# A change to a kernel

A Trainium2 kernel in raw Bass. Each change is traced through the code before it is run; then its result is given, and at the end why.

## The inputs

From the reference program:

~~~python
D_MODEL = 1024
BATCH = 1
SEQ = 512
DEPTH = 1
D_MIX = D_MODEL
HEAD_DIM = 64
ATTN_WIDTH = D_MIX // 2
CONV_WIDTH = D_MIX - ATTN_WIDTH
N_HEADS = ATTN_WIDTH // HEAD_DIM
N_KV_HEADS = 2
GQA_GROUP = N_HEADS // N_KV_HEADS
KV_WIDTH = N_KV_HEADS * HEAD_DIM
N_CONV_GROUPS = CONV_WIDTH // HEAD_DIM
WINDOW = 128
CONV_K = 3
IN_WIDTH = ATTN_WIDTH + 2 * KV_WIDTH + 3 * CONV_WIDTH
N_KEYS = 128
N_EXPERTS = N_KEYS * N_KEYS
PEER_HEADS = 8
PEER_TOPK = 16
D_KEY = 256
D_HALF = D_KEY // 2
PEER_CHUNK = 128
EPS = 1e-6
NEG = -1e30
DEPTH_2 = 2
N_MIXERS = 2
MLA_HEADS = 8
MLA_Q_LORA = 256
MLA_KV_LORA = 256
MLA_NOPE = 128
MLA_ROPE = 64
MLA_V = 128
ROPE_THETA = 10000.0
Q_BLOCK = 128
HGRN_HEADS = 8
HGRN_DK = D_MODEL // HGRN_HEADS
HGRN_DV = D_MODEL // HGRN_HEADS
HGRN_CHUNK = 64
D_FF = ((8 * D_MODEL // 3 + 255) // 256) * 256
D_PLE = 256
LN_EPS = 1e-5
RMS_EPS = 1e-6
DEEPNORM_ALPHA = (2 * DEPTH_2) ** 0.25
DEEPNORM_BETA = (8 * DEPTH_2) ** -0.25
_drawn_inputs = setup_inputs
def setup_inputs(seed=0):
    out = dict(first_inputs(seed))
    for name, value in second_inputs(seed + 1).items():
        if name != "x":
            out[name + "_2"] = value
    return out
def setup_inputs(seed=0):
    import zlib
    import numpy as np
    out = dict(_drawn_inputs(seed))
    spreads = {}
    factors = {'norm1_g': 3.454,
     'b_in': 3.007,
     'attn_sinks': 8.0,
     'attn_out_g': 5.021,
     'conv_out_g': 5.349,
     'b_out': 4.044,
     'norm2_g': 4.016,
     'final_g': 3.237,
     'mla_q_norm_2': 8.0,
     'mla_kv_norm_2': 8.0,
     'hgrn_lb_logits_2': 8.0,
     'hgrn_out_norm_2': 5.839}
    for name, (base, spread) in spreads.items():
        noise = np.random.default_rng([zlib.crc32(name.encode()), seed]).standard_normal(out[name].shape)
        drawn = base * np.exp(spread * noise) if base else spread * noise
        out[name] = __import__('jax').numpy.asarray(drawn.astype(out[name].dtype))
    for name, factor in factors.items():
        out[name] = (out[name] * factor).astype(out[name].dtype)
    return out
~~~

## The kernel

This version passes the check below. Parts that the changes do not touch are left out, as marked.

~~~python
import numpy as np
import concourse.bass as bass
from concourse import mybir
from contextlib import ExitStack
F32 = mybir.dt.float32
F32R = mybir.dt.float32r
U32 = mybir.dt.uint32
I32 = mybir.dt.int32
ALU = mybir.AluOpType
ACT = mybir.ActivationFunctionType
AX = mybir.AxisListType.X
PLANES = 74
P = 128
T = 512
D = 1024
KC = D // P
TB = T // P
RING = 4
SPLIT = 2
BLOCKS = 8
HEADS = 8
HD = 64
NKEY = 128
TOPK = 16
EARLY = 18
TURNING = 2
AMONG = 32
EXP_AT = 14
DENSE = (1, 2, 3)
ROUTES = (1, 2, 0, 3)
# ... lines 31 to 36 stand in the diff
    return 0.27 if i <= 80 else (1.0 if i < 89 else 0.42) if i < 129 else 2.45 if 132 <= i < 138 else 0.3
def deal_routes():
    dealt = [[] for _ in range(len(DENSE) * AMONG)]
    slot, spent = 0, 0.0
    for tb in ROUTES[1:]:
        for i in range(ROUTE_STEPS):
            if tb == 0 and i == 132 and slot < AMONG or spent >= (3.4 if slot < AMONG else 2.5):
                slot, spent = max(slot + 1, AMONG if tb == 0 and i >= 132 else 0), 0.0
            dealt[slot].append((tb, i))
            spent += route_cost(i)
    return dealt
ROUTE_AT = deal_routes()
def last_slot(tb):
    return max(s for s, steps in enumerate(ROUTE_AT) if (tb, ROUTE_STEPS - 1) in steps)
EXP_SLOTS = {tb: min(s for s, steps in enumerate(ROUTE_AT) if (tb, 129) in steps) for tb in ROUTES[1:]}
ROW_PLANES = (48, 54, 58, 0, 4, 8, 12, 40, 44)
ROWS = len(ROW_PLANES)
def place_rows():
    down = UP_SLOTS
    free = [last_slot(0) + 3, last_slot(0) + 4, last_slot(3) + 3] + [down + 1] * 6
    rows, slot = [], free[0]
    while slot < down - 1:
        b = min(range(3), key=lambda a: free[a])
        slot = max(slot, free[b])
        if slot >= down - 1:
            break
        dot = slot + 2
        if dot >= down - 3:
            dot = max(down + 1, rows[-1][2] + 1)
        add = dot + (1 if dot < down else 2)
        rows.append((slot, b, dot, add))
        free[b] = add + 1
        slot += 1
    left = P - len(rows)
    order = [3, 4, 5, 6, 7, 8, 0, 1, 2]
    for k in range(left):
        dot = max(down + 7 + (NKEY - 10) * k // left, rows[-1][2] + 1)
        b = order[k % ROWS]
        slot = max(free[b], dot - 6)
        rows.append((slot, b, dot, dot + 2))
        free[b] = dot + 3
        assert slot + 2 <= dot and dot < down + NKEY
    return rows
ROWS_AT = place_rows()
USES = [sum(r[1] == ROWS_AT[n][1] for r in ROWS_AT[:n + 1]) for n in range(P)]
USED_BY = [max([m + 1 for m in range(n) if ROWS_AT[m][1] == ROWS_AT[n][1]], default=0) for n in range(P)]
def rows_at(slot, what):
    return [n for n in range(P) if ROWS_AT[n][what] == slot]
GATHER, DOT, ADD = 0, 2, 3
def tile_at(slot):
    phase = min(slot // AMONG, len(DENSE))
    return EARLY + (TURNING + AMONG) * phase + (TURNING if phase < len(DENSE) else 0) + slot - AMONG * phase
# ... lines 89 to 95 left out
PARTS = [("w_in", 19), ("w_out", 8), ("w_query", 16), ("keys", 2), ("up", NKEY), ("down", NKEY)]
# ... lines 97 to 106 left out
PRODUCTS = [("w_in", 19), ("w_out", 8), ("w_query", 16), ("keys", 16), ("up", NKEY)]
# ... lines 108 to 132 left out
PARTS_AT = dict(mixed=(32, 36), norm1=(0, 8), mix=(0, 8), norm2=(0, 8), x_mla=(0, 8),
# ... lines 134 to 149 left out
def build(nc, stream, ada_w, x_in, params, positions, expert_rows, ple_in, out, gate_map, gelu_map):
    with ExitStack() as ctx:
        def sb(name, shape, dt=F32):
            return ctx.enter_context(nc.sbuf_tensor(name, shape, dt))
        def sem(name):
            return ctx.enter_context(nc.semaphore(name))
# ... lines 156 to 164 left out
        parts = {name: [overlay(f"{name}_{side}", first, n, F32R) for side, first in zip(("hi", "lo"), PARTS_AT[name])]
# ... lines 166 to 168 left out
        A = sb("A", [P, PLANES, T])
# ... lines 170 to 192 left out
        hi_ready = sem("hi_ready")
        lo_ready = sem("lo_ready")
        tiles_started = sem("tiles_started")
        product_ready = sem("product_ready")
        bank_free = sem("bank_free")
        consts_ready = sem("consts_ready")
        pool_step = sem("pool_step")
        dve_step = sem("dve_step")
        silu_ready = sem("silu_ready")
        lb_in = sem("lb_in")
        lb_exp = sem("lb_exp")
        ada_loaded = [sem(f"ada_loaded{i}") for i in range(6)]
        ada_used = sem("ada_used")
        ada_sums = sem("ada_sums")
        ada_ready = sem("ada_ready")
        sq_ready = sem("sq_ready")
        sq_used = sem("sq_used")
        root_ready = sem("root_ready")
        rstd_ready = sem("rstd_ready")
        spread_ready = sem("spread_ready")
        rstd_spread = sem("rstd_spread")
        scaled_ready = sem("scaled_ready")
        h_ready = sem("h_ready")
        residual_ready = sem("residual_ready")
        mean_ready = sem("mean_ready")
        total_ready = sem("total_ready")
        squares_added = sem("squares_added")
        centered_ready = sem("centered_ready")
        shifted_ready = sem("shifted_ready")
        v_turned = sem("v_turned")
        v_taken = sem("v_taken")
        scores_ready = sem("scores_ready")
        shift_ready = sem("shift_ready")
        exp_ready = sem("exp_ready")
        sink_ready = sem("sink_ready")
        probs_ready = sem("probs_ready")
        pt_ready = sem("pt_ready")
        pt_taken = sem("pt_taken")
        o_ready = sem("o_ready")
        o_taken = sem("o_taken")
        conv_ready = sem("conv_ready")
        gate_in = sem("gate_in")
        gate_exp = sem("gate_exp")
        route_ready = sem("route_ready")
        route_turned = sem("route_turned")
        route_taken = sem("route_taken")
# ... lines 239 to 245 stand in the diff
        rows_loaded = [sem(f"rows_loaded{i}") for i in range(ROWS)]
        tokens_ready = sem("tokens_ready")
        tokens_taken = sem("tokens_taken")
        dots_ready = sem("dots_ready")
        gelu_ready = sem("gelu_ready")
        share_ready = sem("share_ready")
        row_used = sem("row_used")
        acc_taken = sem("acc_taken")
        out_turned = sem("out_turned")
        half_ready = sem("half_ready")
        hot2_begun = sem("hot2_begun")
        hot2_ready = sem("hot2_ready")
        rest_begun = sem("rest_begun")
        mixed_ready = sem("mixed_ready")
        mixed_hi = sem("mixed_hi")
        mixed_lo = sem("mixed_lo")
        sums_ready = sem("sums_ready")
        ones_ready = sem("ones_ready")
        rope_in = sem("rope_in")
        rope_out = sem("rope_out")
        rope_ready = sem("rope_ready")
        ff_ready = sem("ff_ready")
        p_loaded = sem("p_loaded")
        forget_in = sem("forget_in")
        log_ready = sem("log_ready")
        cum_ready = sem("cum_ready")
        decay_in = sem("decay_in")
        decay_ready = sem("decay_ready")
        khat_ready = sem("khat_ready")
        kt_ready = sem("kt_ready")
        kt_taken = sem("kt_taken")
        vt_ready = sem("vt_ready")
        vt_taken = sem("vt_taken")
        out_gate_ready = sem("out_gate_ready")
        hsq_ready = sem("hsq_ready")
        hsum_ready = sem("hsum_ready")
        hroot_ready = sem("hroot_ready")
        hrstd_ready = sem("hrstd_ready")
        gap_ready = sem("gap_ready")
        gap_exp = sem("gap_exp")
        level_ready = sem("level_ready")
        pair_ready = sem("pair_ready")
        masked_ready = sem("masked_ready")
        intra_ready = sem("intra_ready")
        intra_taken = sem("intra_taken")
        delta_ready = sem("delta_ready")
# ... lines 292 to 332 left out
        UR, GR = 16, 24
        gate_ring = A[:, GR:GR + 8, :].rearrange("p (h x) t -> p h (x t)", h=2)[:, :, 0:4 * DN]\
            .rearrange("p h (b n) -> p h b n", b=2 * len(DENSE))
        accf = A[:, 64:74, :].rearrange("p a t -> p (a t)")
        staging = [A[:, first:first + 16, :].rearrange("p a t -> p (a t)").rearrange("p (i t) -> p i t", i=NKEY)
# ... lines 338 to 344 left out
        dense = slice(T - DN, T)
# ... lines 346 to 371 left out
        def hi(name, j):
            return parts[name][0][:, j, :]
        def lo(name, j):
            return parts[name][1][:, j, :]
        NORM = {}
        NORM.update(norm1=(68, 72), heads=(68, 16), norm2=(68, 72), final=(68, 72),
                    cq=(68, 72), ckv=(68, 73), mix0=(68, 72), ffn0=(68, 72), mix1=(68, 72),
                    ffn1=(68, 72))
# ... lines 380 to 422 left out
        def fill_groups(u, half):
            n0 = FILL_FIRST + sum(a + b for a, b in FILL[:u]) + half * FILL[u][0]
            return n0, n0 + FILL[u][half]
        def fill_done(u, half):
            n0, n1 = fill_groups(u, half)
            return range(QKV + n0 // KC, QKV + n1 // KC)
        @block.tensor
        def _(pe):
# ... lines 431 to 451 left out
            def by_token(tiles, operand, kb, p0, first=lambda j: None):
                pe.wait_ge(bank_free, 2 + p0)
                for k in range(kb):
                    wh, wl = tile_in(FIRST[tiles] + k)
                    pe.wait_ge(lo_ready, SPL[operand] + k + 1)
                    for j in range(2 * TB):
                        r, f = slice(j // 2 * P, j // 2 * P + P), slice(j % 2 * 4, j % 2 * 4 + 4)
# ... lines 459 to 550 left out
            def spread_rstd(name):
                pe.wait_ge(rstd_ready, NUMBER[name] + 1)
                for tb in range(TB):
                    row = slice(32 * tb, 32 * tb + 1)
# ... lines 555 to 588 left out
            def win_scores(u):
# ... lines 590 to 593 left out
                for g in range(4):
                    h = kv * 4 + WIN_ORDER[g]
                    r = slice(64 * (h % 2), 64 * (h % 2) + 64)
# ... lines 597 to 604 left out
            for tb in range(TB):
                r = slice(tb * P, (tb + 1) * P)
# ... lines 607 to 708 left out
            for phase in range(len(DENSE)):
                if phase == 0:
                    expert_up(done, EARLY)
                    done += EARLY
                pe.wait_ge(route_ready, ROUTES_BEFORE[phase])
# ... lines 714 to 718 left out
                with pe.Fori(0, AMONG // 2) as i:
                    for s in range(2):
                        for k in range(KC):
                            up_step(done, i, s, k)
                            if k % 2:
                                at = k // 2
                                if at == 0:
                                    pe.wait_ge(hot2_ready, i * 2 + phase * AMONG + s + 1)
                                    pe.wait_ge(gate_bank_free, i * 2 + phase * AMONG + s + 1)
                                pe.wait_ge(onehot_ready, i * 8 + phase * P + s * 4 + at + 1)
                                mm(ps_gates[:, s, at, :], hot2[s][:, at, :], hot1[:, at, :], start=True, stop=True)\
                                    .then_inc(onehot_free, 1)
                done += AMONG
            expert_up(done, NKEY - done)
            pe.wait_ge(bank_free, 2 + PROD["up"] + NKEY)
            pe.wait_ge(gate_bank_free, 2 + DN // 4)
            pe.wait_ge(route_taken, len(DENSE))
            def expert_down(n0, i=0):
                for s in range(4):
# ... lines 738 to 741 left out
                    for b, bank in enumerate(DOWN_BANKS):
                        for half in range(2):
                            d = slice(4 * half, 4 * half + 4)
                            begun, last = three(ps[:, bank + half, :],
                                                tuple(part("mixed", s)[:, b * P:(b + 1) * P] for part in (hi, lo)),
                                                tuple(w[:, d, :].rearrange("p b t -> p (b t)") for w in (wh, wl)),
                                                n == 0, n == NKEY - 1)
                            if b == 0 and half == 0:
                                begun.then_inc(tiles_started, 1)
                        if n == NKEY - 1:
                            last.then_inc(sums_ready, 1)
            expert_down(0)
            with pe.Fori(0, NKEY // 4 - 2) as i:
                expert_down(4, i)
            expert_down(NKEY - 4)
            pe.wait_ge(sums_ready, len(DENSE))
# ... lines 758 to 833 left out
            def mla_scores(m):
# ... lines 835 to 839 left out
                for g in range(2):
# ... lines 841 to 843 left out
                    r = slice(64 * g, 64 * g + 64)
# ... lines 845 to 847 left out
            def mla_between(m, half):
                for i in unit_products(m)[half:half + 1]:
                    qk(i)
                for q, k0, k1 in MLA_TAIL.get(m, ())[half:half + 1]:
# ... lines 852 to 923 left out
            def hgrn_turn(bank, src):
                for tb in range(TB):
                    r = slice(tb * P, (tb + 1) * P)
                    last = nc.tensor.transpose(ps[:, bank, r], src[:, r], ident[:])
                return last
            def hgrn_pairs(h, lv):
# ... lines 930 to 937 left out
                for tb in range(TB):
                    r = slice(tb * P, (tb + 1) * P)
                    last = mm(ps[:, 6 + u % 2, r], k_ap[:, r], q_ap[:, r], start=True, stop=True)
                last.then_inc(pair_ready, 1)
            def hgrn_delta(h, odd):
                if h:
                    pe.wait_ge(state_ready, (NCH - 1) * h)
                for c in range(odd, NCH - 1, 2):
                    r = slice(64 * odd, 64 * odd + 64)
                    w = slice((c // 2) * P, (c // 2) * P + P)
                    last = mm(ps[:, 3 + 2 * odd, w], A[r, HKT, w], A[r, HV + h % 2, w], start=True, stop=True)
                last.then_inc(delta_ready, 1)
            def hgrn_out(h):
# ... lines 951 to 953 left out
                for tb in range(TB):
                    r = slice(tb * P, (tb + 1) * P)
                    mm(ps[:, 4, r], two(HV, h)[:, r], two(HMASK, h)[:, r], start=tb == 0, stop=False,
                       skip_group_check=True)
                for c in range(1, NCH):
                    pe.wait_ge(state_ready, (NCH - 1) * h + c)
                    r = slice(c * CH, (c + 1) * CH)
# ... lines 961 to 1026 left out
        def _(act):
# ... lines 1028 to 1060 left out
            act.sem_inc(gate_bank_free, 2)
# ... lines 1062 to 1136 left out
                if u == UNITS - 2:
                    act.wait_ge(o_taken, TB)
                    head_squares(0, HEADS_EARLY)
                if u == UNITS - 1:
                    g = NUMBER["heads"]
                    fn(early_root[:, g:g + 1], ones[:, 0:1], ACT.Sqrt)
                    head_squares(HEADS_EARLY, HEADS_EARLY + 1)
            attention(0, UNITS, win_exps, win_turned, win_out, win_extra, win_values, win_early)
            act.wait_ge(o_taken, UNITS)
            head_squares(HEADS_EARLY + 1, KC)
            root("heads", HD, 1e-6)
            high("mix", lambda j: plane(MIX + j),
                 lambda j: act.wait_ge(scaled_ready, SCALED["heads"] + j + 1))
            g = NUMBER["norm2"]
            fn(early_root[:, g:g + 1], ones[:, 0:1], ACT.Sqrt)
            for j in range(KC):
                take("w_out", j, plane(PQ + j), ACT.Identity, bias=col("b_out", j))
                if j >= 4:
                    act.wait_ge(sq_used, NSQ["norm2"] + j - 3)
                act.wait_ge(residual_ready, RES["w_out"] + j + 1)
                fn(plane(NORM["norm2"][0] + j % 4), X[:, j, :], ACT.Square).then_inc(sq_ready, 1)
            root("norm2", D, 1e-6)
            act.wait_ge(ada_ready, 5)
            for j in range(KC):
                act.wait_ge(scaled_ready, SCALED["norm2"] + j + 1)
                fn(plane(TMPH + j), plane(TMPH + j), ACT.Identity, bias=ada_col(SHIFT2, j)).then_inc(shifted_ready, 1)
            high("norm2", lambda j: plane(TMPH + j), lambda j: act.wait_ge(shifted_ready, KC + j + 1))
            act.wait_ge(tokens_ready, 1)
            fn(tokens, ps[:, 4:6, :].rearrange("p a t -> p (a t)"), ACT.Copy).then_inc(tokens_taken, 1)
            for j in range(16):
                if j < KC:
                    act.wait_ge(lo_ready, SPL["norm2"] + j + 1)
                take("w_query", j, plane(STAGE + j))
            for t in range(2):
                for tb in range(TB):
                    for f in range(2):
                        take("keys", t * 8 + tb * 2 + f, plane(SCORES + 4 * tb + 2 * t + f))
            def gelu_one(n0, s, i=0, waits=True):
                n, p = n0 + s, PROD["up"] + n0 + s
                if waits:
                    act.wait_ge(gelu_stored[s], i * 16 + 16 * (n // 2))
                act.wait_ge(product_ready, i * 2 + p + 1)
                fn(gelu_out_[:, s, :], ps[:, p % 2, 0:DN], ACT.Gelu).then_inc(bank_free, 1)
                act.wait_ge(bank_free, i * 2 + 2 + p + 1)
                act.dma_start(gelu_map[bass.ds(i * 2 + n, 1)].rearrange("i j t -> j i t"),
                              gelu_out_[:, s:s + 1, :]).then_inc(gelu_stored[s], 16)
# ... lines 1183 to 1195 stand in the diff
                fn(g_ap, g_ap, ACT.Exp).then_inc(gate_exp, 1)
            def hot_rows(phase, b):
                for k in range(4):
                    last = fn(hot2[b % 2][:, k, :], iota[:], ACT.Abs, scale=-1.0, bias=turned[:, 1, 4 * b + k:4 * b + k + 1])
                last.then_inc(hot2_begun, 1)
                act.wait_ge(hot2_begun, phase * AMONG + b + 1)
                fn(hot2[b % 2], hot2[b % 2], ACT.Relu, scale=-1.0, bias=ones[:, 0:1]).then_inc(hot2_ready, 1)
            def weigh(n):
                act.wait_ge(dots_ready, n + 1)
                fn(shares[:, n:n + 1], dots[:, n:n + 1], ACT.Gelu).then_inc(gelu_ready, 1)
                act.wait_ge(gelu_ready, n + 1)
                fn(shares[:, n:n + 1], shares[:, n:n + 1], ACT.Copy, scale=gates[:, n:n + 1]).then_inc(share_ready, 1)
            ps_gates = ps[:, 6:8, :].rearrange("p b (t i) -> p b i t", t=4)
            for k in range(EARLY):
                gelu_one(k // 2 * 2, k % 2, waits=k >= 2)
                if k == EXP_AT:
                    exp_gates(0)
            done = EARLY
            for phase in range(len(DENSE)):
                act.wait_ge(route_turned, phase + 1)
                fn(turned, ps[:, 2, 0:3 * P].rearrange("p (a t) -> p a t", a=3), ACT.Copy).then_inc(route_taken, 1)
                if phase == 0:
                    act.wait_ge(bank_free, 2 + PROD["keys"] + 16)
                act.wait_ge(route_taken, phase + 1)
                for b in range(2):
                    hot_rows(phase, b)
                gelu_out(done)
                done += TURNING
                for b in range(AMONG):
# ... lines 1225 to 1232 stand in the diff
                    if b + 2 < AMONG:
                        hot_rows(phase, b + 2)
                    gelu_one(done + b // 2 * 2, b % 2)
                    for i, tb in enumerate(ROUTES):
                        if i and EXP_SLOTS[tb] == slot:
# ... lines 1238 to 1248 stand in the diff
                act.dma_start(A[:, UR + m % 8:UR + m % 8 + 1, 0:DN], gelu_map[m:m + 1].rearrange("i j t -> j i t"))\
                    .then_inc(ring_loaded[m % 8], 16)
            def high_mixed(n):
                act.wait_ge(mixed_ready, n + 1)
                if n >= 4:
                    act.wait_ge(tiles_started, FIRST["down"] + n - 2)
                fn(hi("mixed", n % 4)[:, 0:DN], A[:, UR + n % 8, 0:DN], ACT.Copy).then_inc(mixed_hi, 1)
                if 4 <= n < NKEY - 4:
# ... lines 1257 to 1262 stand in the diff
                act.wait_ge(tiles_started, n - SPLIT + 2)
                for half, ready in ((0, half_ready), (1, whi_ready)):
                    b = slice(4 * half, 4 * half + 4)
                    fn(whi[n % SPLIT][:, b, :], ring[n % RING][:, b, :], ACT.Copy).then_inc(ready, 1)
            for k in range(TAIL):
# ... lines 1268 to 1283 stand in the diff
                if m + 2 < NKEY:
                    high_weights(FIRST["down"] + m + 2)
                if m + 4 < NKEY:
                    high_mixed(m + 4)
                if m == POS_AT:
                    act.wait_ge(route_ready, 4)
                    act.dma_start(plane(POS).bitcast(I32), positions).then_inc(pos_loaded, 16)
                if m == SIN_AT:
                    act.wait_ge(rope_in, 1)
                    fn(plane(SIN), plane(SIN), ACT.Sin)
                    fn(plane(COS), plane(COS), ACT.Sin).then_inc(rope_out, 1)
                for n in rows_at(UP_SLOTS + m - 1, DOT):
                    weigh(n)
            for n in rows_at(UP_SLOTS + NKEY - 1, DOT):
                weigh(n)
            for b in range(TB):
                if b == 0:
                    act.wait_ge(row_used, P)
                else:
                    act.wait_ge(sums_ready, b)
                bank = DOWN_BANKS[b - 1] if b else 4
                fn(A[:, SUM_PLANES[b]:SUM_PLANES[b] + 2, :], ps[:, bank:bank + 2, :], ACT.Copy).then_inc(acc_taken, 1)
            norm("final", lambda j: X[:, j, :], lambda j: act.wait_ge(residual_ready, RES["peer"] + j + 1), D, 1e-6)
            high("x_mla", lambda j: X[:, j, :], lambda j: act.wait_ge(scaled_ready, SCALED["final"] + j + 1))
            def latent(j):
                return plane(DOWN + j)
            def latent_ready(j):
                act.wait_ge(bank_free, 2 + PROD["dqkv"] + j + 1)
            take("dqkv", 0, latent(0))
            take("dqkv", 1, latent(1))
            squares("ckv", latent, latent_ready)
            take("dqkv", 2, latent(2))
            root("ckv", 256, 1e-6)
            take("dqkv", 3, latent(3))
            squares("cq", lambda j: latent(2 + j), lambda j: latent_ready(2 + j))
            take("dqkv", 4, latent(4))
            root("cq", 256, 1e-6)
            high("ckv", lambda j: plane(CKN + j), lambda j: act.wait_ge(scaled_ready, SCALED["ckv"] + j + 1))
            take("dqkv", 5, latent(5))
            high("cq", lambda j: plane(CQN + j), lambda j: act.wait_ge(scaled_ready, SCALED["cq"] + j + 1))
            def take_values(name, at, first):
                for j in range(2 * TB):
                    act.wait_ge(product_ready, PROD[name] + at + j + 1)
                    fn(A[:, first + 4 * (j % 2):first + 4 * (j % 2) + 4, j // 2 * P:j // 2 * P + P],
                       ps[:, j, :].rearrange("p (h e) -> p h e", h=4), ACT.Copy).then_inc(bank_free, 1)
            take_values("uv", 0, VM)
            def take_qk(i):
# ... lines 1331 to 1376 left out
            def ffn_and_ple(f):
# ... lines 1378 to 1380 left out
                with act.Fori(0, FF // 2) as i:
                    for j in range(2):
# ... lines 1383 to 1388 left out
                        fn(parts[f"ff{f}"][0][:, bass.ds(i * 2 + j, 1), :], gated[:, j:j + 1, :], ACT.Copy)\
# ... lines 1390 to 1475 left out
        def _(dve):
# ... lines 1477 to 1540 left out
            def ada_accumulate(g, k0=0, k1=4):
                part, half = divmod(g, 2)
# ... lines 1543 to 1546 left out
                for k in range(k0, k1):
                    dve.wait_ge(*ada_signal(g, k))
                    c = 4 * half + k
# ... lines 1550 to 1737 left out
                    own.do(v.tensor_tensor(pick, pick, best_ff[:, :, f, :].unsqueeze(2).broadcast_to([P, 8, TOPK, TOPK]),
                                           ALU.mult))
                else:
                    own.do(v.tensor_reduce(routed[:, f, :], pick3, AX, ALU.add))
            def finish_route(tb, k):
                g_ap = (gates if tb == 0 else routed[:, 2, :]).rearrange("p (h k) -> p h k", h=8)
                own.wait()
                if k == 0:
                    v.tensor_tensor(g_ap, top, top[:, :, 0:1].broadcast_to([P, 8, TOPK]), ALU.subtract)\
                        .then_inc(gate_in, 1)
                elif k == 1:
                    own.do(v.tensor_scalar(hi_i, top_i, 4, None, ALU.logical_shift_right))
                    own.do(v.tensor_scalar(lo_i, top_i, 15, None, ALU.bitwise_and))
                elif k == 2:
                    own.do(v.tensor_copy(place1, hi_i))
                    own.do(v.tensor_copy(place2, lo_i))
                elif k < 9:
                    look_up(tb, (k - 3) // 3, (k - 3) % 3)
                elif k == 9 and tb == 0:
                    own.do(v.scalar_tensor_tensor(out=routed[:, 0, :], in0=routed[:, 0, :], scalar=float(NKEY),
                                                  in1=routed[:, 1, :], op0=ALU.mult, op1=ALU.add))
                elif k == 10 and tb == 0:
                    own.do(v.tensor_copy(index, routed[:, 0, :]))
                elif k == 11:
                    dve.wait_ge(gate_exp, ROUTES.index(tb) + 1)
                    own.do(v.tensor_reduce(total, g_ap, AX, ALU.add))
                elif k == 12:
                    own.do(v.reciprocal(total, total))
                elif k == 13:
                    v.tensor_tensor(g_ap, g_ap, total.unsqueeze(2).broadcast_to([P, 8, TOPK]), ALU.mult)\
                        .then_inc(route_ready, 1)
            def route_step(tb, i):
                if i < 80:
                    top_half(tb, i // 16, i % 16)
                elif i == 80:
                    own.wait()
                    own.do(v.tensor_copy(best_f, best_i))
                elif i < 129:
                    top_pair(tb, (i - 81) // 8, (i - 81) % 8)
                elif i < ROUTE_STEPS:
                    finish_route(tb, i - 129)
            def one_hot(phase, tok):
                dve.wait_ge(onehot_free, phase * P + tok + 1)
                t = slice(tok, tok + 1)
                v.tensor_scalar(hot1[:, tok % 4, :], grid, turned[:, 0, t], turned[:, 2, t], ALU.is_equal,
                                ALU.mult).then_inc(onehot_ready, 1)
            def mix(n):
# ... lines 1785 to 1791 stand in the diff
                dve.wait_ge(whi_ready, n + 1)
                b = slice(4, 8)
                v.tensor_tensor(rest[:, b, :], raw[:, b, :], h[:, b, :].bitcast(F32), ALU.subtract).then_inc(split_ready, 1)
            def low_mixed(n):
                dve.wait_ge(mixed_hi, n + 1)
                v.tensor_tensor(lo("mixed", n % 4)[:, 0:DN], A[:, UR + n % 8, 0:DN],
                                hi("mixed", n % 4)[:, 0:DN].bitcast(F32), ALU.subtract).then_inc(mixed_lo, 1)
            def dot(n):
                dve.wait_ge(rows_loaded[ROWS_AT[n][1]], 16 * USES[n])
                u = row_buffer(n)[:, 0:D]
                v.scalar_tensor_tensor(out=u, in0=u, scalar=1.0, in1=tokens, op0=ALU.mult, op1=ALU.mult,
                                       accum_out=dots[:, n:n + 1]).then_inc(dots_ready, 1)
            def add_value(n):
                dve.wait_ge(share_ready, n + 1)
                values = row_buffer(n)[:, D:2 * D].rearrange("p (a t) -> p a t", a=2)
                by = shares[:, n:n + 1]
                if n == 0:
                    ins = v.tensor_scalar(row_sums, values, by, None, ALU.mult)
                else:
                    dve.wait_ge(row_used, n)
                    ins = v.scalar_tensor_tensor(out=row_sums, in0=values, scalar=by, in1=row_sums, op0=ALU.mult,
                                                 op1=ALU.add)
                ins.then_inc(row_used, 1)
            def rope_angles():
                ang, k, r = plane(ANG), plane(ANG + 1), plane(SIN)
                dve.wait_ge(pos_loaded, 16)
                own.do(v.tensor_copy(ang, plane(POS).bitcast(I32)))
                own.wait()
                own.do(v.tensor_scalar(ang, ang, col("inv_freq"), None, ALU.mult))
                own.wait()
                own.do(v.tensor_scalar(k, ang, 1.0 / (2.0 * np.pi), None, ALU.mult))
                own.wait()
                own.do(v.tensor_scalar(k, k, ROUND, None, ALU.add))
                own.wait()
                own.do(v.tensor_scalar(k, k, -ROUND, None, ALU.add))
                own.wait()
                for c in TWO_PI:
                    own.do(v.scalar_tensor_tensor(out=ang, in0=k, scalar=-c, in1=ang, op0=ALU.mult, op1=ALU.add))
                    own.wait()
                own.do(v.tensor_scalar(ang, ang, float(np.float32(3.1415925)), float(np.float32(-3.1415925)), ALU.min,
                                       ALU.max))
                own.wait()
                own.do(v.tensor_scalar(r, ang, 1.0, None, ALU.mult))
                own.do(v.scalar_tensor_tensor(out=k, in0=ang, scalar=-1.0, in1=ang, op0=ALU.mult, op1=ALU.max))
                own.wait()
                v.tensor_scalar(plane(COS), k, -1.0, float(np.pi / 2), ALU.mult, ALU.add).then_inc(rope_in, 1)
# ... lines 1838 to 1840 left out
            for phase in range(len(DENSE)):
                dve.wait_ge(route_taken, phase + 1)
                for b in range(AMONG):
                    slot = phase * AMONG + b
                    for tok in range(4 * b, 4 * b + 4):
                        one_hot(phase, tok)
# ... lines 1847 to 1852 left out
            for slot in range(len(DENSE) * AMONG, UP_SLOTS):
# ... lines 1854 to 1863 left out
            for m in range(NKEY):
# ... lines 1865 to 1868 left out
                if m + 2 < NKEY:
                    low_weights(FIRST["down"] + m + 2)
                if m + 4 < NKEY:
                    low_mixed(m + 4)
                if m + 5 < NKEY:
# ... lines 1874 to 1876 left out
            for slot in range(UP_SLOTS + NKEY, UP_SLOTS + NKEY + 2):
# ... lines 1878 to 1973 left out
            def ffn_and_ple(f):
                layer_norm(f"mix{f}", "ln_mix_g", "ln_mix_b")
                ff_hi, ff_lo = parts[f"ff{f}"]
# ... lines 1977 to 2117 left out
        def _(pool):
# ... lines 2119 to 2126 left out
            own.do(g.memset(win_mask[:], 0.0))
            own.do(g.memset(diag_mask[:], 0.0))
            own.do(g.memset(scan_keep[:], 1.0))
            own.wait()
            own.do(g.memset(scan_keep[:].rearrange("p (c t) -> p c t", c=NCH)[:, :, 0:1], 0.0))
            own.do(g.iota(iota[:], [[1, P]], base=0, channel_multiplier=0, allow_small_or_imprecise_dtypes=True))
            own.do(g.memset(pick_halves[0:64, 28:30], 1.0))
            own.wait()
            own.do(g.memset(pick_halves[64:P, 30:32], 1.0))
            own.wait()
            select(ident[:], ALU.not_equal, 1.0, 0, [[-1, P]], 1)
            select(win_mask[:], ALU.is_ge, NEG, P, [[-1, 2 * P]], 1)
            select(win_mask[:], ALU.is_gt, NEG, 0, [[1, 2 * P]], -1)
            select(diag_mask[:], ALU.is_ge, NEG, 0, [[-1, P]], 1)
            def split(slot, n, i=0, held=True):
                raw, h, rest = ring[slot], whi[slot % SPLIT], wlo[slot % SPLIT]
                pool.wait_ge(weights_loaded[slot], i * 16 + 16 * (n // RING + 1))
                if n >= SPLIT and held:
                    pool.wait_ge(tiles_started, i * RING + n - SPLIT + 2)
                pool.sem_inc(split_begun, 1)
                g.tensor_scalar(h[:], raw[:], 1.0, 0.0, ALU.mult, ALU.add).then_inc(whi_ready, 1)
                pool.wait_ge(whi_ready, i * RING + n + 1)
                g.tensor_tensor(rest[:], raw[:], h[:].bitcast(F32), ALU.subtract).then_inc(split_ready, 1)
            def loaded(n):
                pool.wait_ge(weights_loaded[n % RING], 16 * (n // RING + 1))
                pool.wait_ge(split_ready, n)
                pool.sem_inc(whi_ready, 1)
                pool.sem_inc(split_ready, 1)
            def split_tiles(n0, n1):
                loops = (n1 - n0) // RING
                if loops:
                    with pool.Fori(0, loops) as i:
                        for n in range(n0, n0 + RING):
                            split(n % RING, n, i)
                for n in range(n0 + loops * RING, n1):
                    split(n % RING, n)
            def low_weights(n):
                raw, h, rest = ring[n % RING], whi[n % SPLIT], wlo[n % SPLIT]
                pool.wait_ge(half_ready, n - FIRST["down"] - 1)
                b = slice(0, 4)
                g.tensor_tensor(rest[:, b, :], raw[:, b, :], h[:, b, :].bitcast(F32), ALU.subtract).then_inc(rest_begun, 1)
            def gather(n):
                b = ROWS_AT[n][1]
                if USED_BY[n]:
                    pool.wait_ge(row_used, USED_BY[n])
                elif b < 3:
                    pool.wait_ge(route_ready, 4 if b == 2 else 3)
# ... lines 2174 to 2181 stand in the diff
            pool.sem_inc(whi_ready, 1)
            pool.sem_inc(split_ready, 1)
            split(1, 1)
            split(2, 2, held=False)
            own.do(g.memset(level_mask[:], 0.0))
            for lv in range(LEVELS):
                m = 2 ** lv
                nb = P // (2 * m)
                second = level_mask[:, lv, :].rearrange("p (b two m) -> p b two m", two=2, m=m)[:, :, 1, :]
                own.wait()
                own.do(g.memset(second, 1.0))
                select(second, ALU.is_ge, 0.0, 0, [[-2 * m, nb], [0, m]], 1)
                select(second, ALU.is_ge, 0.0, m - 1, [[2 * m, nb], [0, m]], -1)
            own.wait()
            pool.sem_inc(consts_ready, 1)
            done = 3
            for name in UNSPLIT[1:]:
                if name == "ffn_in1":
                    break
                n = FIRST[name]
                if name == "dqkv":
                    begun = tile_at(ROWS_AT[0][GATHER]) + 1
                    split_tiles(done, FIRST["up"] + begun)
                    for t in range(begun, NKEY + 2):
                        split((FIRST["up"] + t) % RING, FIRST["up"] + t)
                        for slot in range(UP_SLOTS):
                            if tile_at(slot) + 1 == t:
                                for row in rows_at(slot, GATHER):
                                    gather(row)
                    for m in range(NKEY):
                        if m + 2 < NKEY:
                            low_weights(FIRST["down"] + m + 2)
                        for row in rows_at(UP_SLOTS + m, GATHER):
                            gather(row)
                else:
                    split_tiles(done, n)
                loaded(n)
                split((n + 1) % RING, n + 1)
                done = n + 2
                if name != "hgrn":
                    split((n + 2) % RING, n + 2, held=False)
                    done = n + 3
            def gaps(h, lv):
                e = h * LEVELS + lv
                m = 2 ** lv
                gv = two(HG, h).rearrange("p (b two m) -> p b two m", two=2, m=m)
# ... lines 2228 to 2327 left out
def kernel(**inputs):
# ... lines 2329 to 2331 left out
    parts = {}
# ... lines 2333 to 2337 left out
    parts["w_in"] = by_output(w[:, pick])
    parts["w_out"] = by_output(a["w_out"])
    parts["w_query"] = by_output(a["w_query"])
    keys = np.stack([a["peer_keys1"], a["peer_keys2"]], axis=1)
    parts["keys"] = keys.reshape(16, P, P).transpose(0, 2, 1)
    u = a["peer_u"].reshape(NKEY, P, KC, P).transpose(0, 2, 3, 1)
    parts["up"] = u.reshape(-1, P, P)
    parts["down"] = a["peer_v"].reshape(NKEY, P, KC, P).transpose(0, 2, 1, 3).reshape(-1, P, P)
    w = a["mla_w_dqkv_2"][0]
    turn = np.r_[544:576, 512:544]
    parts["dqkv"] = by_output(w[:, np.r_[256:512, 0:256, 512:576, 512:576, turn, turn]])
    wq = a["mla_w_uq_2"][0].reshape(256, HEADS, 192)
    w = a["mla_w_ukv_2"][0].reshape(256, HEADS, 256)
    parts["uv"] = blocks(w[:, :, 128:256].reshape(256, -1)).reshape(-1, P, P)
    turn = np.r_[160:192, 128:160]
    def of_pair(p):
        h = slice(2 * p, 2 * p + 2)
# ... lines 2355 to 2357 left out
    parts["qk"] = by_output(np.concatenate(of_pair(0) + of_keys(0) + of_pair(1) + of_pair(2) + of_keys(1) + of_pair(3),
                                           axis=1))
    parts["w_o"] = by_output(a["mla_w_o_2"][0])
    for i in range(2):
        w = a["ffn_w_in_2"][i].reshape(D, 2, FF, P).transpose(0, 2, 1, 3).reshape(D, -1)
        parts[f"ffn_in{i}"] = by_output(w)
        parts[f"ffn_down{i}"] = by_output(a["ffn_w_down_2"][i], pad=24 - FF)
        parts[f"ple_gate{i}"] = by_output(a["ple_w_gate_2"][i])
        parts[f"ple_proj{i}"] = by_output(a["ple_w_proj_2"][i])
    w = a["hgrn_w_in_2"][0]
    parts["hgrn"] = by_output(w.reshape(D, 4, HEADS, P)[:, (1, 2, 3, 0)].transpose(0, 2, 1, 3).reshape(D, -1))
    parts["hgrn_o"] = by_output(a["hgrn_w_o_2"][0])
    flat = np.concatenate([parts[name] for name, n in PARTS if n])
# ... lines 2371 to 2395 left out
    gate_map = nc.dram_tensor("gate_map", [NKEY // 4, P, 2 * len(DENSE), 4 * 64], F32, kind="Internal").ap()
    gelu_map = nc.dram_tensor("gelu_map", [NKEY, P, DN], F32, kind="Internal").ap()
    build(nc, *args, out, gate_map, gelu_map)
# ... lines 2399 to 2401 left out
~~~

## The check

Each version is built for the chip and then run in the instruction-level simulator with its race detector on. The run must end, and the outputs must be finite and agree with the reference within bounds. A version can fail by a data race, a semaphore race, a deadlock, NaN or inf, wrong values, a read of memory that it has not written, or a refusal by the build. The simulator fills memory that was never written with NaN and refuses most reads of bytes that still belong to an earlier tile.

## Change 1, to the kernel above

~~~diff
--- before.py
+++ after.py
@@ -31,6 +31,7 @@
 ROUTE_STEPS = 143
 ROUTES_BEFORE = (1, 2, 4)
 DN = P * len(DENSE)
+PIECES = 8
 TAIL = NKEY - EARLY - len(DENSE) * (TURNING + AMONG)
 UP_SLOTS = len(DENSE) * AMONG + TAIL
 def route_cost(i):
@@ -239,7 +240,7 @@
         onehot_ready = sem("onehot_ready")
         onehot_free = sem("onehot_free")
         gate_bank_free = sem("gate_bank_free")
-        gate_stored = [sem(f"gate_stored{q}") for q in range(2)]
+        gate_stored = [sem(f"gate_stored{half}") for half in range(2)]
         gelu_stored = [sem(f"gelu_stored{i}") for i in range(2)]
         ring_loaded = [sem(f"ring_loaded{i}") for i in range(8)]
         gates_loaded = [sem(f"gates_loaded{i}") for i in range(2)]
@@ -1183,13 +1184,12 @@
             def gelu_out(n0, i=0, waits=True):
                 for s in range(2):
                     gelu_one(n0, s, i, waits)
-            def store_gates(phase, half):
+            def store_gates(phase, half, e):
                 act.wait_ge(gate_bank_free, 2 + phase * AMONG + (half + 1) * AMONG // 2)
-                for q in range(2):
-                    g = slice(q * NKEY // 8, (q + 1) * NKEY // 8)
-                    r = slice(q * NKEY // 2, (q + 1) * NKEY // 2)
-                    act.dma_start(gate_map[g, :, 2 * phase + half, :].rearrange("g j n -> j g n"),
-                                  staging[half][:, r, :].rearrange("p (g i) t -> p g (i t)", i=4)).then_inc(gate_stored[q], 16)
+                g = slice(e * NKEY // 4 // PIECES, (e + 1) * NKEY // 4 // PIECES)
+                r = slice(e * NKEY // PIECES, (e + 1) * NKEY // PIECES)
+                act.dma_start(gate_map[g, :, 2 * phase + half, :].rearrange("g j n -> j g n"),
+                              staging[half][:, r, :].rearrange("p (g i) t -> p g (i t)", i=4)).then_inc(gate_stored[half], 16)
             def exp_gates(i):
                 act.wait_ge(gate_in, i + 1)
                 g_ap = gates if ROUTES[i] == 0 else routed[:, 2, :]
@@ -1225,8 +1225,7 @@
                     slot = phase * AMONG + b
                     half = b // 16
                     if phase and b % 16 == 0:
-                        for q in range(2):
-                            act.wait_ge(gate_stored[q], 16 * (2 * phase - 1 + half))
+                        act.wait_ge(gate_stored[half], 16 * PIECES * phase)
                     act.wait_ge(onehot_free, 4 + phase * P + 4 * b + 4)
                     fn(staging[half][:, :, b % 16 * 4:b % 16 * 4 + 4], ps_gates[:, b % 2, :, :], ACT.Copy)\
                         .then_inc(gate_bank_free, 1)
@@ -1238,11 +1237,12 @@
                             exp_gates(i)
                     for n in rows_at(slot, DOT):
                         weigh(n)
-                    if b % 16 == 15:
-                        store_gates(phase, half)
+                    if b % 16 < PIECES and (phase or half):
+                        store_gates(phase - 1 + half, 1 - half, b % 16)
                 done += AMONG
-            def load_gates(m):
-                act.dma_start(gate_ring[:, m // 4 % 2], gate_map[m // 4:m // 4 + 1].rearrange("g j b n -> (g j) b n"))\
+            def load_gates(m, parts=2 * len(DENSE)):
+                act.dma_start(gate_ring[:, m // 4 % 2, 0:parts, :],
+                              gate_map[m // 4:m // 4 + 1, :, 0:parts, :].rearrange("g j b n -> (g j) b n"))\
                     .then_inc(gates_loaded[m // 4 % 2], 16)
             def load_mixed(m):
                 act.wait_ge(gelu_stored[m % 2], 16 * (m // 2 + 1))
@@ -1257,6 +1257,8 @@
                     act.wait_ge(mixed_lo, n - 3)
                     load_mixed(n + 4)
                     if n % 4 == 0:
+                        if n == 4:
+                            act.wait_ge(gate_stored[1], 16 * PIECES * len(DENSE))
                         load_gates(n + 4)
             def high_weights(n):
                 act.wait_ge(weights_loaded[n % RING], 16 * (n // RING + 1))
@@ -1268,16 +1270,15 @@
                 gelu_one(done + k // 2 * 2, k % 2)
                 for n in rows_at(len(DENSE) * AMONG + k, DOT):
                     weigh(n)
+                if k < 4:
+                    for e in range(2 * k, 2 * k + 2):
+                        store_gates(len(DENSE) - 1, 1, e)
+                    act.wait_ge(gate_stored[0], 16 * PIECES * len(DENSE))
+                    for s in range(2 * k, 2 * k + 2):
+                        load_mixed(s)
                 if k == 1 or k == 3:
-                    for q in range(2):
-                        act.wait_ge(gate_stored[q], 16 * 5)
-                    for s in range(4):
-                        load_mixed(2 * (k - 1) + s)
-                if k == 5:
-                    for q in range(2):
-                        act.wait_ge(gate_stored[q], 16 * 6)
-                    for m in (0, 4):
-                        load_gates(m)
+                    act.wait_ge(gate_stored[1], 16 * PIECES * (len(DENSE) - 1))
+                    load_gates(2 * (k - 1), 2 * len(DENSE) - 1)
             for n in range(4):
                 high_mixed(n)
             for m in range(NKEY):
@@ -1785,7 +1786,14 @@
                 dve.wait_ge(ring_loaded[n % 8], 16 * (n // 8 + 1))
                 dve.wait_ge(gates_loaded[n // 4 % 2], 16 * (n // 8 + 1))
                 a = A[:, UR + n % 8, 0:DN].rearrange("p (b t) -> p b t", b=2 * len(DENSE))
-                v.tensor_tensor(a, a, gate_ring[:, n // 4 % 2, :, n % 4 * 64:n % 4 * 64 + 64], ALU.mult)                    .then_inc(mixed_ready, 1)
+                gate = gate_ring[:, n // 4 % 2, :, n % 4 * 64:n % 4 * 64 + 64]
+                if n >= 8:
+                    v.tensor_tensor(a, a, gate, ALU.mult).then_inc(mixed_ready, 1)
+                    return
+                dve.wait_ge(gate_bank_free, 2 + len(DENSE) * AMONG)
+                last = 2 * len(DENSE) - 1
+                v.tensor_tensor(a[:, 0:last, :], a[:, 0:last, :], gate[:, 0:last, :], ALU.mult)
+                v.tensor_tensor(a[:, last, :], a[:, last, :], staging[1][:, n, :], ALU.mult).then_inc(mixed_ready, 1)
             def low_weights(n):
                 raw, h, rest = ring[n % RING], whi[n % SPLIT], wlo[n % SPLIT]
                 dve.wait_ge(rest_begun, n - FIRST["down"] - 1)
@@ -2174,8 +2182,8 @@
                 elif b < 7:
                     pool.wait_ge(product_ready, PROD["up"] + NKEY)
                 else:
-                    for q in range(2):
-                        pool.wait_ge(gate_stored[q], 16 * 6)
+                    for half in range(2):
+                        pool.wait_ge(gate_stored[half], 16 * PIECES * len(DENSE))
                 g.indirect_dma_start(out=row_buffer(n), out_offset=None, in_=expert_rows,
                                      in_offset=bass.IndirectOffsetOnAxis(ap=index[:, n:n + 1], axis=0))\
                     .then_inc(rows_loaded[ROWS_AT[n][1]], 16)
~~~

### Trace

**Step 1. Hunks in order.**
- `PIECES = 8`.
- `gate_stored` renamed by half, still two semaphores.
- `store_gates(phase, half, e)`: one DMA of `staging[half]` rows 16e..16e+15 to `gate_map` groups 4e..4e+3, +16 on `gate_stored[half]`.
- Phase loop wait: `gate_stored[half] >= 128*phase`.
- Stores are spread over `b % 16 < 8` of the following half. `load_gates` gains `parts`.
- `high_mixed`: at n = 4, waits `gate_stored[1] >= 384`.
- Tail: last half stored at k = 0..3, `load_mixed` two per trip, `load_gates(0, 5)` and `load_gates(4, 5)`.
- `mix`: for n < 8 the sixth part comes from `staging[1][:, n, :]`.
- `gather`: buffers 7 and 8 wait for 384 on both semaphores.

**Step 2. Constants and shapes.** TAIL = 128 − 18 − 3·34 = 8, DN = 384. `g` spans 128//4//8 = 4 groups and `r` spans 16 rows, which is 4 groups of `i=4`. Each `staging` is 16 planes × 512 = 8192 elements, so [P, 128, 64]. `staging[1][:, n, :]` is [P, 64], the same as `a[:, 5, :]`. Both are fp32 SBUF from partition 0, legal for VectorE. The shapes agree.

**Step 3. Store schedule.** The call is `store_gates(phase - 1 + half, 1 - half, b % 16)`.
- Phase 0, b 0..7: skipped. b 16..23: (0, 0, e), sem0 reaches 128.
- Phase 1, b 0..7: (0, 1, e), sem1 128. b 16..23: (1, 0, e), sem0 256.
- Phase 2, b 0..7: (1, 1, e), sem1 256. b 16..23: (2, 0, e), sem0 384.
- Tail: (2, 1, 0..7), sem1 384.

All six parts and all 32 groups are covered. Each store waits `gate_bank_free >= 2 + 32·phase + 16·(half+1)`. For (0,0) that is 18, reached when the copy of b = 15 completes, and for (2,1) it is 98, the total. Those copies are issued earlier on ACT, so these waits end.

**Step 4. Refill of staging.** Phase 1, b = 0 waits sem0 ≥ 128 and b = 16 waits sem1 ≥ 128. Phase 2 waits 256 on each. Can other increments meet these? At phase 1, b = 0 only 8 DMAs have been issued on sem0, and the next batch starts at b = 16, after the wait. For sem1 the next batch starts in phase 2. Each wait equals the full issued total. The Trainium skill, page "DMA: Bandwidth & Descriptors", warns that DMAs sharing a semaphore can fill each other's counts, which cannot bite when the wait is the whole sum.

**Step 5. Tail waits.** `gate_stored[0] >= 384` is the full sum, issued in phase 2. The other line is `act.wait_ge(gate_stored[1], 16 * PIECES * (len(DENSE) - 1))`, that is 256, at k = 1 and k = 3. It is meant to cover the batch (1, 1, e). The earlier waits on sem1 are listed:
- phase 1, b = 16: 128.
- phase 2, b = 16: `16 * PIECES * phase` = 256.

By k = 1, four new DMAs (2, 1, 0..3) are in flight on sem1, so 256 could in principle be met by them. ACT has, however, already passed a wait for 256 at phase 2, b = 16, before issuing any of them. The value was fixed at 256 by exactly 16 DMAs, and the tail wait is redundant. No ambiguity arises here.

**Step 6. `load_gates(0, 5)` and `load_gates(4, 5)`.** They read `gate_map` groups 0 and 1, parts 0..4. Parts 0, 2, 4 are covered by sem0 ≥ 384, parts 1 and 3 by sem1 ≥ 256. The in-flight stores write part 5 only, which is 256 separate elements per row and disjoint from the read. `gates_loaded[0]` and `[1]` each still get 16, matching `mix` for n < 8.

**Step 7. Destinations against staging.** `load_mixed(0..7)` writes planes UR + s = 16..23, and `gate_ring` is planes 24..31. The first planes of `staging` stand in a left-out line. The passing code gives a constraint. It loaded planes 16..23 after `16 * 5` on both semaphores, which is all stores through (2, 0), and loaded `gate_ring` only after `16 * 6`, which includes (2, 1). The first pattern fits `staging[0]` covering planes 16..23. The second raises a question: does `gate_ring` overlap `staging[1]`, or was the wait only for the `gate_map` read of part 5? A 16-plane `staging[0]` that holds 16..23 and starts at 16 covers 16..31, which puts `gate_ring` inside `staging[0]`. The new loads follow sem0 ≥ 384, so that case is ordered. The read of part 5 explains the old `16 * 6` by itself, so the printed lines show no overlap with `staging[1]`.

**Step 8. Earlier `load_mixed`.** It now runs s = 2k, 2k+1 at trip k. It waits `gelu_stored[m % 2] >= 16·(m//2+1)`, at most 64, while about 60 stores per semaphore have been issued. `gelu_one` has already waited `16 * (n // 2)` with n ≥ 120 on slot 0 by k = 0. On slot 1 the last phase trip, n = 119, waited 16·59. Rows 0..7 of `gelu_map` landed long before, also for s = 1 at k = 0.

**Step 9. DVE read of `staging[1]`.** `dve.wait_ge(gate_bank_free, 2 + len(DENSE) * AMONG)` = 98 orders it after the last ACT copy. The stores only read the same bytes. The values match: part 5 of group n//4 at columns (n%4)·64 is `staging[1]` row 4g + i = n. The two `tensor_tensor` instructions write disjoint parts of `a` and neither reads the other's output. Only the second increments `mixed_ready`, and the Trainium skill, page "PSUM — Partial Sum Buffer", states the VectorE queue is strict FIFO, so the first is taken as finished by then.

**Step 10. Who overwrites `staging[1]` next?** In the passing code it was free once sem ≥ 96. Two writers are candidates.
- `hi/lo("mixed")` overlay at 32 and 36, written by `high_mixed(0..3)` and `low_mixed`. Previously `high_mixed(0)` followed ACT's `16 * 6` wait at k = 5. That wait is removed, and the replacement comes only at n = 4. If these overlays share bytes with `staging[1]`, then `high_mixed(0)` races a `mix` read. The `overlay` lines and the `staging` origin are left out, so this stays open.
- Gathers into buffers 7 and 8 (`ROW_PLANES` 40, 44) wait for both store semaphores, which suggests that `staging[1]` covers planes 40..47, hence 32..47. Rows 0..7 are 512 elements, the first plane of `staging[1]`, so `mix` would read plane 32 and not 40..47.

With `staging[1]` at 32..47 and `mixed=(32, 36)` as planes of `A`, which `norm1=(0, 8)` sized pairs support, `hi("mixed", 0)` is plane 32. `high_mixed(0)` waits only `mixed_ready >= 1`, then writes columns 0..383 of plane 32, which are rows 0..5 of `staging[1]`. `mix(1..5)` read those rows, and `mix(1)` has no order against that write.

**Step 11. Later loads.** `load_gates(8)` at n = 4 reads part 5 after sem1 ≥ 384, the full sum. It overwrites ring slot 0 after `mixed_ready >= 5`. Pool's waits for 384 are full sums and are reached without Pool's help beyond the passing code's chain.

**Step 12. Weighing.** Counts, shapes and liveness close. The dropped `16 * 6` wait left `high_mixed(0..3)` unordered against the new `staging[1]` reads. The printed constants 16..31, 32, 36, 40, 44 point to `staging[1]` at planes 32..47, overlapping the `mixed` parts, though the origin itself is unprinted. The forecast is a data race on plane 32.

Verdict before the run: it fails with a data race (chance of passing: 30 in 100).

### Result

The version failed with a data race.

~~~text
RaceCondition: Single-core race (core 0)
WRITE(mixed_hi) without proper synchronization with prior op READ(A) which is DVE instruction #1267, but this WRITE is only synchronized with DVE instructions through #1265.
Prior Instruction I-13721 : DVE TensorTensor out=[dt.float32@A_set+9024:[[37888, 128], [1, 64]]] in=[dt.float32@A_set+9024:[[37888, 128], [1, 64]], dt.float32@A_set+16448:[[37888, 128], [1, 64]]] op=AluOpType.mult  update:S[mixed_ready]++1
Current Instruction I-8334 : ACT Activation wait:S[mixed_ready]>=1 out=[dt.float32r@mixed_hi_set:[[2048, 128], [1, 384]]] in=[dt.float32@A_set+8192:[[37888, 128], [1, 384]], 0, 1, 0] func=ActivationFunctionType.Copy  update:S[mixed_hi]++1
~~~

## Trying a fix

Step 10 found it: A+16448 is plane 32, row 1 of `staging[1]`, read by `mix(1)` as DVE #1267; `high_mixed(0)` overwrites that plane through `mixed_hi` after `mixed_ready>=1`, through #1265. Rows 0 to 5 must be consumed, and stores (2, 1, e) finished, before that write.

~~~diff
--- before.py
+++ after.py
@@ -1258,6 +1258,4 @@
                     load_mixed(n + 4)
                     if n % 4 == 0:
-                        if n == 4:
-                            act.wait_ge(gate_stored[1], 16 * PIECES * len(DENSE))
                         load_gates(n + 4)
             def high_weights(n):
@@ -1280,4 +1278,5 @@
                     act.wait_ge(gate_stored[1], 16 * PIECES * (len(DENSE) - 1))
                     load_gates(2 * (k - 1), 2 * len(DENSE) - 1)
+            act.wait_ge(gate_stored[1], 16 * PIECES * len(DENSE))
             for n in range(4):
                 high_mixed(n)
@@ -1788,11 +1787,15 @@
                 a = A[:, UR + n % 8, 0:DN].rearrange("p (b t) -> p b t", b=2 * len(DENSE))
                 gate = gate_ring[:, n // 4 % 2, :, n % 4 * 64:n % 4 * 64 + 64]
-                if n >= 8:
-                    v.tensor_tensor(a, a, gate, ALU.mult).then_inc(mixed_ready, 1)
-                    return
-                dve.wait_ge(gate_bank_free, 2 + len(DENSE) * AMONG)
-                last = 2 * len(DENSE) - 1
-                v.tensor_tensor(a[:, 0:last, :], a[:, 0:last, :], gate[:, 0:last, :], ALU.mult)
-                v.tensor_tensor(a[:, last, :], a[:, last, :], staging[1][:, n, :], ALU.mult).then_inc(mixed_ready, 1)
+                if n == 0:
+                    dve.wait_ge(gate_bank_free, 2 + len(DENSE) * AMONG)
+                    for s in range(8):
+                        dve.wait_ge(ring_loaded[s], 16)
+                    tails = A[:, UR:UR + 8, DN - 64:DN]
+                    own.do(v.tensor_tensor(tails, tails, staging[1][:, 0:8, :], ALU.mult))
+                    own.wait()
+                if n < 8:
+                    last = 2 * len(DENSE) - 1
+                    a, gate = a[:, 0:last, :], gate[:, 0:last, :]
+                v.tensor_tensor(a, a, gate, ALU.mult).then_inc(mixed_ready, 1)
             def low_weights(n):
                 raw, h, rest = ring[n % RING], whi[n % SPLIT], wlo[n % SPLIT]
~~~

`mix(0)` now consumes all eight staged rows and waits for that multiply before `mixed_ready` reaches 1; the moved full-sum wait protects the stores and `load_gates(8)`. Waiting for eight loads needs only tail trip 3, whereas the passing kernel already needed trip 5 before `mix(0)`, so a deadlock is unlikely. The left-out placement of `staging` and further overlays remain the main risk. Chance of passing: 84 in 100.

The patched version passed the check.

The patch cures the reported race and keeps the part-5 read. The run does not test the moved `gate_stored[1]` wait alone, and the patched version was not run on a chip. `mix(0)` waits for eight loads, and `high_mixed(0)` waits for every store from `staging[1]`. Of the stores (2, 1, e) only (2, 1, 0) reads plane 32, so the sentence before the patch asked too much of that write when it named them all. The first try's forecast rested on left-out lines for `staging` and other overlays.

## Why change 1 failed

A write must be ordered after every earlier read of its bytes by another engine; the message applies that rule. Before the change, `mix` took gates only from `gate_ring`, and the `16 * 6` wait finished the stores first. A chip would be exposed too: the Trainium skill, page "Trainium Architecture — The Big Picture", says engines synchronize only through semaphores, so `mix(1)` could multiply by overwritten gates.

The trace in hindsight. Step 12 is false in part: it blames the dropped wait for the unordered `staging[1]` reads and sets `high_mixed(0..3)` against them, but those reads lie in plane 32, which among these four only `high_mixed(0)` writes. The dropped `16 * 6` wait bears on the stores and would not by itself order the DVE reads. Step 10 decided the case.

Step 10 rested on left-out lines, inferring the `staging[1]` origin and the overlay from `ROW_PLANES` and `mixed=(32, 36)`; the reported offset and conflict bear both out. Step 7's origin of 16 for `staging[0]` was a guess that the message does not show. Step 11 leaned on "the passing code's chain".

To carry over. When a change adds a later read of a staging buffer, map the buffer to its planes and list every overlay that writes them. Check that each write is ordered after every earlier reader of the bytes it covers, DMA stores included, and not only after the reader with its own index.
